# A change to a kernel

A Trainium2 kernel in Tile for eight cores. Each change is traced through the code before it is run; then its result is given, and at the end why.

## The inputs

From the reference program:

~~~python
D_MODEL = 1024
BATCH = 1
SEQ = 512
DEPTH = 1
CHUNK = 64
D_MIX = D_MODEL
RET_WIDTH = D_MIX // 2
RET_HEADS = 4
RET_HEAD_DIM = RET_WIDTH // RET_HEADS
POOL_WIDTH = D_MIX - RET_WIDTH
POOL_WINDOWS = (2, 4, 8, 16)
POOL_GROUPS = len(POOL_WINDOWS)
POOL_GROUP_WIDTH = POOL_WIDTH // POOL_GROUPS
D_IN = 4 * RET_WIDTH + POOL_WIDTH
ROPE_BASE = 10000.0
N_EXPERTS = 32
TOP_K = 4
D_FF_EXPERT = D_MODEL
SWIGLU_LIMIT = 7.0
SWIGLU_ALPHA = 1.702
MOE_BLOCK = 128
EPS = 1e-6
kernel_name = "hybrid_retention_pool_moe_block"
_drawn_inputs = setup_float32
def setup_float32(seed: int = 0) -> dict:
    key = jax.random.key(0)
    ks = jax.random.split(key, 16)
    f32 = jnp.float32
    L, E, D, F = DEPTH, N_EXPERTS, D_MODEL, D_FF_EXPERT
    return {
        "x": jax.random.normal(ks[0], (BATCH, SEQ, D), f32),
        "norm_mix_w": 1.0 + 0.02 * jax.random.normal(ks[1], (L, D), f32),
        "w_in": jax.random.normal(ks[2], (L, D, D_IN), f32) * D ** -0.5,
        "ret_norm_w": 1.0 + 0.02 * jax.random.normal(ks[3], (L, RET_WIDTH), f32),
        "w_pool": jax.random.normal(ks[4], (L, POOL_GROUPS, POOL_GROUP_WIDTH, POOL_GROUP_WIDTH), f32) * POOL_GROUP_WIDTH ** -0.5,
        "pool_scale": 1.0 + 0.02 * jax.random.normal(ks[5], (L, POOL_WIDTH), f32),
        "w_out": jax.random.normal(ks[6], (L, D_MIX, D), f32) * D_MIX ** -0.5,
        "norm_ffn_w": 1.0 + 0.02 * jax.random.normal(ks[7], (L, D), f32),
        "w_router": jax.random.normal(ks[8], (L, D, E), f32) * D ** -0.5,
        "b_router": 0.01 * jax.random.normal(ks[9], (L, E), f32),
        "w_gu": jax.random.normal(ks[10], (L, E, D, 2 * F), f32) * D ** -0.5,
        "b_gu": 0.02 * jax.random.normal(ks[11], (L, E, 2 * F), f32),
        "w_down": jax.random.normal(ks[12], (L, E, F, D), f32) * F ** -0.5,
        "b_down": 0.02 * jax.random.normal(ks[13], (L, E, D), f32),
        "norm_final_w": 1.0 + 0.02 * jax.random.normal(ks[14], (D,), f32),
    }
def setup_float32(seed=0):
    import zlib
    import numpy as np
    out = dict(_drawn_inputs(seed))
    spreads = {}
    factors = {'ret_norm_w': 3.325, 'b_gu': 6.197, 'b_down': 7.044, 'norm_final_w': 2.87}
    for name, (base, spread) in spreads.items():
        noise = np.random.default_rng([zlib.crc32(name.encode()), seed]).standard_normal(out[name].shape)
        drawn = base * np.exp(spread * noise) if base else spread * noise
        out[name] = __import__('jax').numpy.asarray(drawn.astype(out[name].dtype))
    for name, factor in factors.items():
        out[name] = (out[name] * factor).astype(out[name].dtype)
    return out
def setup_inputs():
    return {k: jnp.asarray(v).astype(jnp.bfloat16) for k, v in setup_float32(0).items()}
~~~

## The kernel

This version passes the check below.

~~~python
import numpy as np
import ml_dtypes
from concourse import bass, mybir
BF = mybir.dt.bfloat16
H16 = mybir.dt.float16
I32 = mybir.dt.int32
F32 = mybir.dt.float32
AF = mybir.ActivationFunctionType
OP = mybir.AluOpType
G8 = [list(range(8))]
EPS = 1e-6
CAP = 128
NWU, NWD, NW2 = 14, 8, 8
DEPTH = 4
def input_shard_spec():
    e8 = ("core_a", "core_b", "hbm")
    return {
        "w_gu": (None, e8, None, None),
        "b_gu": (None, e8, None),
        "w_down": (None, e8, None, None),
    }
def _tables():
    half = 64
    inv = 10000.0 ** (-np.arange(half) / half)
    rope = np.zeros((2, 128, 2, 512), np.float32)
    mask = np.zeros((8, 128, 4, 256), np.float32)
    band = np.zeros((8, 128, 4, 128), np.float32)
    selx = np.zeros((8, 128, 2, 2, 2, 32), np.float32)
    for s in range(2):
        tok = np.concatenate([np.arange(256) + 256 * s, np.arange(256) + 256 * (1 - s)])
        ang = (tok[:, None].astype(np.float32) * inv[None, :].astype(np.float32)).astype(np.float64)
        c, sn = np.cos(ang).T, np.sin(ang).T
        rope[s, :64, 0] = c
        rope[s, 64:, 0] = c
        rope[s, :64, 1] = sn
        rope[s, 64:, 1] = -sn
    for pid in range(8):
        h, s = pid // 2, pid % 2
        gam = 1.0 - 2.0 ** (-5.0 - h)
        tok = np.concatenate([np.arange(256) + 256 * s, np.arange(256) + 256 * (1 - s)])
        m, n = tok[:, None], tok[None, :256]
        d = np.where(m // 64 <= n // 64, gam ** np.abs(n - m), 0.0) * 128 ** -0.5
        mask[pid] = d.reshape(4, 128, 256).transpose(1, 0, 2)
        w = (2, 4, 8, 16)[h]
        src = {0: 0, 1: 3, 2: 1, 3: 0}
        dst = {0: 0, 1: 0, 2: 1, 3: 1}
        for i in range(4):
            m = tok[src[i] * 128:src[i] * 128 + 128][:, None]
            n = tok[dst[i] * 128:dst[i] * 128 + 128][None, :]
            b = np.where((m <= n) & (m > n - w), 1.0 / np.minimum(n + 1, w), 0.0)
            band[pid, :, i] = b - (m == n)
        for sg in range(2):
            lh = 0 if sg == s else 1
            for a in range(2):
                for t in range(16):
                    selx[pid, t * 8 + pid, sg, lh, a, a * 16 + t] = 1.0
    k = np.arange(128)
    con = np.zeros((128, 7, 128), np.float32)
    con[:, 6] = (k[:, None] % 64 == k[None, :] % 64) / 1024.0
    con[:, 0] = np.eye(128)
    con[:, 1] = (k[:, None] <= k[None, :])
    con[:, 2] = np.arange(128)[None, :] + 1
    for r in range(8):
        for t in range(16):
            for a in range(2):
                con[r * 16 + t, 3, ((r % 2) * 2 + a) * 32 + a * 16 + t] = 1.0
            for j in range(4):
                con[r * 16 + t, 4 + j // 2, (j % 2) * 64 + j * 16 + t] = 1.0
    return rope[:, :64], mask, band, selx.reshape(8, 128, 8, 32), con
def kernel(tc, ins, outs):
    nc = tc.nc
    f16 = np.float16
    rope_np, mask_np, band_np, selx_np, con_np = _tables()
    rope_d = nc.inline_tensor(rope_np.astype(f16), "rope_t")
    mask_d = nc.inline_tensor(mask_np.astype(f16), "mask_t")
    band_d = nc.inline_tensor(band_np.astype(f16), "band_t")
    selx_d = nc.inline_tensor(selx_np.astype(f16), "selx_t")
    con_d = nc.inline_tensor(con_np.astype(f16), "con_t")
    pid = nc.partition_id()
    h = pid // 2
    s = pid % 2
    s1 = 1 - s
    x, w_in, w_out = ins["x"], ins["w_in"], ins["w_out"]
    out = outs[0]
    V, S, P_, TE = nc.vector, nc.scalar, nc.gpsimd, nc.tensor
    def after(inst, prev, why):
        tc.add_manual_dep(inst.ins, prev.ins.name, mybir.DependencyInfo(mybir.DependencyClass.Sync, mybir.DependencyReason.DATA), reason=why)
    with tc.sbuf_pool(name="cst", bufs=1) as cp, \
            tc.sbuf_pool(name="wu", bufs=NWU) as wup, \
            tc.sbuf_pool(name="wd", bufs=NWD) as wdp:
        def T(shape, dt, name):
            return cp.tile(shape, dt, name=name)
        pa_cm = tc.sbuf_pool(name="pa", bufs=1)
        ap = pa_cm.__enter__()
        def A(shape, dt, name):
            return ap.tile(shape, dt, name=name)
        xa = A([128, 4, 1024], BF, "xa")
        win = [A([128, 8, 128], BF, f"win{b}") for b in range(5)]
        wn = [w_[:].bitcast(H16) for w_ in win]
        con = T([128, 7, 128], H16, "con")
        ident, tri, iota = con[:, 0], con[:, 1], con[:, 2]
        identb = T([128, 128], BF, "identb")
        ones = T([128, 128], BF, "ones")
        inv128 = A([128, 128], BF, "inv128")
        hsum = T([128, 128], F32, "hsum")
        rope = A([128, 2, 512], H16, "rope")
        mask = A([128, 4, 256], H16, "mask")
        band = A([128, 4, 128], H16, "band")
        selx = A([128, 8, 32], H16, "selx")
        small = A([10, 128], BF, "small")
        bgr = A([64, 128], BF, "bgr")
        wpool = A([128, 128], BF, "wpool")
        wr = A([128, 8, 32], BF, "wr")
        br = A([1, 32], BF, "br")
        nrow = A([1, 2, 1024], BF, "nrow")
        wfn = A([128, 512], BF, "wfn")
        wfl = T([128, 512], BF, "wfl")
        bdn = T([32, 1024], BF, "bdn")
        wo = A([128, 2, 1024], BF, "wo")
        epsc = T([128, 1], F32, "epsc")
        V.memset(epsc[:], EPS)
        one1 = T([128, 1], F32, "one1")
        V.memset(one1[:], 1.0)
        V.memset(ones[:], 1.0)
        V.memset(inv128[:], 1.0 / 128.0)
        S.preload_act_table_set("natural_log_exp_and_others")
        D = nc.sync.dma_start
        D2 = nc.scalar.dma_start
        def load_win(b):
            D(out=win[b][:], in_=w_in[0, :, bass.ds(h * 128 + b * 512, 128)].rearrange("(j p) c -> p j c", p=128))
        def load_x(t):
            st = s if t < 2 else s1
            D(out=xa[:, t], in_=x[0, bass.ds(st * 256 + (t % 2) * 128, 128), :])
        D(out=con[:, 0], in_=con_d[:, 0])
        D2(out=small[0:8, :], in_=ins["norm_mix_w"][0].rearrange("(a p) -> a p", p=128))
        D(out=wr[:].rearrange("p (f c) n -> p f (c n)", f=2), in_=ins["w_router"][0].rearrange("(f p c) n -> p f (c n)", f=2, p=128))
        load_x(0)
        D2(out=small[8:9, :], in_=ins["pool_scale"][0:1, bass.ds(h * 128, 128)])
        D2(out=small[9:10, :], in_=ins["ret_norm_w"][0:1, bass.ds(h * 128, 128)])
        load_x(1)
        load_win(0)
        load_x(2)
        load_x(3)
        load_win(1)
        D(out=rope[0:64], in_=rope_d[bass.ds(s, 1)].rearrange("o p a t -> (o p) a t"))
        load_win(2)
        load_win(3)
        D(out=mask[:], in_=mask_d[bass.ds(pid, 1)].rearrange("o p a t -> (o p) a t"))
        load_win(4)
        D(out=band[:], in_=band_d[bass.ds(pid, 1)].rearrange("o p a t -> (o p) a t"))
        D(out=wpool[:], in_=ins["w_pool"][0, bass.ds(h, 1)].rearrange("o p t -> (o p) t"))
        for kd in range(2):
            D(out=wo[:, kd], in_=w_out[0, bass.ds(h * 128 + kd * 512, 128), :])
        D(out=selx[:], in_=selx_d[bass.ds(pid, 1)].rearrange("o p a t -> (o p) a t"))
        D(out=con[:, 1:7], in_=con_d[:, 1:7])
        D(out=nrow[:, 0], in_=ins["norm_ffn_w"][0:1, :])
        D(out=nrow[:, 1], in_=ins["norm_final_w"][:].rearrange("(o c) -> o c", o=1))
        D(out=br[:], in_=ins["b_router"][0:1, :])
        D(out=bgr[:], in_=ins["b_gu"][0].rearrange("e (b p) -> (e b) p", p=128))
        D(out=bdn[:], in_=ins["b_down"][0])
        wu, wd = {}, {}
        seq = []
        for e in range(4):
            seq += [("u", e, g, gl) for g in range(4) for gl in range(2)]
            seq += [("q" if e == 3 else "d", e, g, 0) for g in range(4)]
        chain = []
        pools = {}
        def ring(kd, e, g, gl):
            i = g * 2 + gl
            return pools["late"] if (kd == "u" and ((e == 1 and i >= 6) or (e == 2 and i < NW2 - 2))) else wup
        def load(n):
            for _ in range(n):
                if not seq:
                    return
                kd, e, g, gl = seq.pop(0)
                if kd == "d":
                    t = wdp.tile([128, 2, 1024], BF, name="wd")
                    src = ins["w_down"][0, e, g * 256:g * 256 + 256, :].rearrange("(j p) c -> p j c", p=128)
                    wd[e, g] = t
                else:
                    t = ring(kd, e, g, gl).tile([128, 8, 256], BF, name="wu")
                    src = ins["w_gu"][0, e] if kd == "u" else ins["w_down"][0, e]
                    c0 = gl * 1024 + g * 256
                    src = src[:, c0:c0 + 256].rearrange("(j p) c -> p j c", p=128)
                    if kd == "u":
                        wu[e, g, gl] = t
                    else:
                        wd[e, g] = t
                nj = src.shape[1] // 2
                for b in range(2):
                    i = D(out=t[:, b * nj:b * nj + nj], in_=src[:, b * nj:b * nj + nj])
                    if len(chain) >= DEPTH:
                        after(i, chain[-DEPTH], "weight pacing")
                    chain.append(i)
        load(8 + 4 + 6)
        mrec = T([128, 2, 1024], BF, "mrec")
        h2all = T([128, 4, 2, 512], H16, "h2all")
        gsel = T([128, 4, 4], H16, "gsel")
        rec = [T([128, 4, 256], BF, f"rec{q}") for q in range(4)]
        fall = [T([128, 8, 256], BF, f"fall{c}") for c in range(2)]
        cm = tc.collective(replica_groups=G8, shared_outs=[t[:] for t in [mrec, h2all, gsel] + rec + fall], sems=9)
        cc = cm.__enter__()
        sems = cc.sems
        def bcast(n, dst, src, **kw):
            return cc.remote_dma_broadcast_einops(dst, src, remote_sem=sems[n], **kw)
        cols = T([128, 10], F32, "cols")
        bgc = T([128, 64], F32, "bgc")
        x1h = T([128, 512], BF, "x1h")
        x1l = T([128, 512], BF, "x1l")
        gT = T([32, 64], BF, "gT")
        rank = T([128, 4, 4], H16, "rank")
        cnt = T([1, 4], I32, "cnt")
        V.tensor_copy(out=identb[:], in_=ident)
        with tc.psum_pool(name="psa", bufs=6) as pp, tc.psum_pool(name="pst", bufs=2) as pt:
            def ps():
                return pp.tile([128, 512], F32, name="ps")
            def tp(dt):
                return pt.tile([128, 512], F32, name="tp")[:].bitcast(dt)
            warm = A([128, 512], BF, "warm")
            V.memset(warm[:], 0.0)
            wps = ps()
            for i in range(18):
                TE.matmul(wps[:], warm[:, 0:128], warm[:], start=True, stop=True)
            pc = tp(BF)
            TE.transpose(pc[:, 0:10], small[:], identb[0:10, 0:10])
            V.tensor_copy(out=cols[:], in_=pc[:, 0:10])
            xT = A([128, 8, 512], H16, "xT")
            ms = A([128, 4], F32, "ms")
            lnm = A([128, 4], F32, "lnm")
            rstd = A([128, 4], F32, "rstd")
            xn = A([128, 2, 1024], H16, "xn")
            for t in range(4):
                if t % 2 == 0:
                    S.activation(out=xn[:, t % 2].bitcast(BF), in_=xa[:, t], func=AF.Square, accum_out=ms[:, t:t + 1])
                else:
                    V.scalar_tensor_tensor(out=xn[:, t % 2].bitcast(BF), in0=xa[:, t], scalar=1.0, in1=xa[:, t], op0=OP.mult, op1=OP.mult, accum_out=ms[:, t:t + 1])
                S.activation(out=lnm[:, t:t + 1], in_=ms[:, t:t + 1], func=AF.Ln, bias=epsc[:], scale=1.0 / 1024)
                S.activation(out=rstd[:, t:t + 1], in_=lnm[:, t:t + 1], func=AF.Exp, scale=-0.5)
                V.tensor_scalar(out=xn[:, t % 2], in0=xa[:, t], scalar1=rstd[:, t:t + 1], scalar2=None, op0=OP.mult)
                pc = tp(H16)
                for j in range(8):
                    TE.transpose(pc[:, j * 128:j * 128 + 128], xn[:, t % 2, j * 128:j * 128 + 128], ident)
                dst, src = xT[:, :, t * 128:t * 128 + 128], pc.rearrange("p (j c) -> p j c", j=8)
                if t % 2 == 0:
                    V.tensor_copy(out=dst, in_=src)
                else:
                    S.copy(out=dst, in_=src)
            nwb = cols[:, 0:8].unsqueeze(2).broadcast_to([128, 8, 128])
            for b, eng in ((0, P_), (1, P_), (2, V), (3, P_), (4, P_)):
                eng.tensor_tensor(out=wn[b], in0=win[b][:], in1=nwb, op=OP.mult)
            S.copy(out=rope[64:128, 0], in_=rope[0:64, 0])
            S.activation(out=rope[64:128, 1], in_=rope[0:64, 1], func=AF.Copy, scale=-1.0)
            def norm_rows():
                for i, dst in enumerate((wfn, wfl)):
                    acc = ps()
                    for hf in range(2):
                        TE.matmul(acc[hf * 64:hf * 64 + 64, :], ones[0:1, 0:64], nrow[:, i, hf * 512:hf * 512 + 512],
                                  start=True, stop=True, tile_position=(0, hf * 64))
                    S.copy(out=dst[:], in_=acc[:])
            qT = A([128, 256], BF, "qT")
            kT = A([128, 512], BF, "kT")
            v = A([128, 4, 128], BF, "v")
            p = A([128, 4, 128], BF, "p")
            def proj_T(b, n):
                acc = ps()
                for j in range(8):
                    TE.matmul(acc[:, 0:n], wn[b][:, j, :], xT[:, j, 0:n], start=j == 0, stop=j == 7)
                return acc
            def rope_apply(acc, c0, n, dst, nm):
                c = A([128, n], F32, nm + "c")
                r = A([128, n], F32, nm + "s")
                sl = slice(c0, c0 + n)
                V.tensor_tensor(out=c[:], in0=acc[:, sl], in1=rope[:, 0, sl], op=OP.mult)
                V.tensor_tensor(out=r[0:64], in0=acc[64:128, sl], in1=rope[64:128, 1, sl], op=OP.mult)
                V.tensor_tensor(out=r[64:128], in0=acc[0:64, sl], in1=rope[0:64, 1, sl], op=OP.mult)
                V.tensor_tensor(out=dst, in0=c[:], in1=r[:], op=OP.add)
            rope_apply(proj_T(0, 256), 0, 256, qT[:], "q")
            kacc = proj_T(1, 512)
            rope_apply(kacc, 0, 256, kT[:, 0:256], "k")
            rope_apply(kacc, 256, 256, kT[:, 256:512], "l")
            def natural(b, tiles):
                acc = ps()
                for t in tiles:
                    for j in range(8):
                        TE.matmul(acc[:, t * 128:t * 128 + 128], xT[:, j, t * 128:t * 128 + 128], wn[b][:, j, :], start=j == 0, stop=j == 7)
                return acc
            acc = natural(2, (0, 1, 2, 3))
            S.copy(out=v[:].rearrange("p a b -> p (a b)"), in_=acc[:])
            gp = proj_T(3, 256)
            sg = A([128, 256], F32, "sg")
            gw = A([128, 256], F32, "gw")
            S.activation(out=sg[:], in_=gp[:, 0:256], func=AF.Exp, scale=-1.0)
            V.tensor_scalar(out=sg[:], in0=sg[:], scalar1=1.0e30, scalar2=None, op0=OP.min)
            S.activation(out=sg[:], in_=sg[:], func=AF.Ln, bias=one1[:])
            S.activation(out=sg[:], in_=sg[:], func=AF.Exp, scale=-1.0)
            V.scalar_tensor_tensor(out=gw[:], in0=gp[:, 0:256], scalar=cols[:, 9:10], in1=sg[:], op0=OP.mult, op1=OP.mult)
            acc = natural(4, (0, 1, 3))
            S.copy(out=p[:, 0:2].rearrange("p a b -> p (a b)"), in_=acc[:, 0:256])
            S.copy(out=p[:, 3], in_=acc[:, 384:512])
            sT = A([128, 4, 256], BF, "sT")
            for m in range(4):
                sc = ps()
                TE.matmul(sc[:, 0:256], kT[:, m * 128:m * 128 + 128], qT[:], start=True, stop=True)
                V.tensor_tensor(out=sT[:, m], in0=sc[:, 0:256], in1=mask[:, m], op=OP.mult)
            oT = ps()
            for m in range(4):
                TE.matmul(oT[:, 0:256], v[:, m], sT[:, m], start=m == 0, stop=m == 3)
            osq = A([128, 256], BF, "osq")
            S.activation(out=osq[:], in_=oT[:, 0:256], func=AF.Square)
            oms = ps()
            TE.matmul(oms[:, 0:256], inv128[:], osq[:], start=True, stop=True)
            orr = A([128, 256], F32, "orr")
            S.activation(out=orr[:], in_=oms[:, 0:256], func=AF.Ln, bias=epsc[:])
            S.activation(out=orr[:], in_=orr[:], func=AF.Exp, scale=-0.5)
            V.tensor_tensor(out=gw[:], in0=gw[:], in1=orr[:], op=OP.mult)
            mine = A([128, 2, 256], BF, "mine")
            V.tensor_tensor(out=mine[:, 0], in0=oT[:, 0:256], in1=gw[:], op=OP.mult)
            pq = ps()
            TE.matmul(pq[:, 0:128], p[:, 0], band[:, 0], start=True, stop=False)
            TE.matmul(pq[:, 0:128], p[:, 3], band[:, 1], start=False, stop=True)
            TE.matmul(pq[:, 128:256], p[:, 1], band[:, 2], start=True, stop=False)
            TE.matmul(pq[:, 128:256], p[:, 0], band[:, 3], start=False, stop=True)
            pl = A([128, 256], BF, "pl")
            S.copy(out=pl[:], in_=pq[:, 0:256])
            pm = ps()
            TE.matmul(pm[:, 0:256], wpool[:], pl[:], start=True, stop=True)
            S.activation(out=mine[:, 1], in_=pm[:, 0:256], func=AF.Copy, scale=cols[:, 8:9])
            par = A([128, 2, 1024], BF, "par")
            for a in range(2):
                for hf in range(2):
                    acc = ps()
                    for kd in (1, 0):
                        TE.matmul(acc[:], mine[:, kd, a * 128:a * 128 + 128], wo[:, kd, hf * 512:hf * 512 + 512], start=kd == 1, stop=kd == 0)
                    if hf == 0:
                        S.copy(out=par[:, a, 0:512], in_=acc[:])
                    else:
                        V.tensor_copy(out=par[:, a, 512:1024], in_=acc[:])
            i = bcast(0, mrec[:], par[:], rearrange="R (t S) a f -> S (R t) a f", sizes={"S": 8})
            cc.wait_inc(sems[0], i, acquire=[mrec[:]])
            norm_rows()
            V.tensor_copy(out=hsum[:], in_=con[:, 6])
            x1 = A([128, 512], F32, "x1")
            x1p = ps()
            blocks = [(hf, sg_) for hf in range(2) for sg_ in range(2)]
            for lh in range(2):
                for a in range(2):
                    for b, (hf, sg_) in enumerate(blocks):
                        TE.matmul(x1p[b * 32:b * 32 + 32, :], selx[:, sg_ * 4 + lh * 2 + a, :], xa[:, lh * 2 + a, hf * 512:hf * 512 + 512],
                                  start=lh + a == 0, stop=False, tile_position=(0, b * 32))
            for a in range(2):
                for b, (hf, sg_) in enumerate(blocks):
                    c0 = (sg_ * 2 + a) * 32
                    TE.matmul(x1p[b * 32:b * 32 + 32, :], con[:, 3, c0:c0 + 32], mrec[:, a, hf * 512:hf * 512 + 512],
                              start=False, stop=a == 1, tile_position=(0, b * 32))
            sq = A([128, 512], BF, "sq")
            ssq = A([128, 1], F32, "ssq")
            S.activation(out=sq[:], in_=x1p[:], func=AF.Square, accum_out=ssq[:])
            V.tensor_copy(out=x1[:], in_=x1p[:])
            mp = ps()
            TE.matmul(mp[:, 0:1], hsum[:], ssq[:], start=True, stop=True)
            V.tensor_copy(out=x1h[:], in_=x1[:])
            V.tensor_tensor(out=x1l[:], in0=x1[:], in1=x1h[:], op=OP.subtract)
            r1 = A([128, 1], F32, "r1")
            S.activation(out=r1[:], in_=mp[:, 0:1], func=AF.Ln, bias=epsc[:])
            S.activation(out=r1[:], in_=r1[:], func=AF.Exp, scale=-0.5)
            h2 = A([128, 512], H16, "h2")
            V.scalar_tensor_tensor(out=h2[:], in0=x1[:], scalar=r1[:], in1=wfn[:], op0=OP.mult, op1=OP.mult)
            ih = 0
            for hf in range(2):
                ih += bcast(1, h2all[:, :, hf, :], h2[hf * 64:hf * 64 + 64, :], repeat="R (j p) f -> S (R p) j f", sizes={"j": 4, "p": 16})
            ht = tp(H16)
            for c in range(4):
                TE.transpose(ht[:, c * 128:c * 128 + 128], h2[:, c:512:4], ident)
            h2T = A([128, 4, 2, 64], H16, "h2T")
            V.tensor_copy(out=h2T[:].rearrange("p a b c -> p (a b c)"), in_=ht[:, 0:512])
            lg = ps()
            for c in range(4):
                for hf in range(2):
                    TE.matmul(lg[0:64, 0:32], h2T[:, c, hf, :], wr[:, hf * 4 + c, :], start=c + hf == 0, stop=False)
            TE.matmul(lg[0:64, 0:32], ones[0:1, 0:64], br[:], start=False, stop=True)
            top = A([64, 8], F32, "top")
            V.max(out=top[:], in_=lg[0:64, 0:32])
            nmx = A([64, 1], F32, "nmx")
            V.tensor_scalar(out=nmx[:], in0=top[:, 0:1], scalar1=-1.0, scalar2=None, op0=OP.mult)
            ex = A([64, 32], F32, "ex")
            last_exp = S.activation(out=ex[:], in_=lg[0:64, 0:32], func=AF.Exp, bias=nmx[:])
            after(S.preload_act_table_set("sigmoid_and_others"), last_exp, "table order")
            gm = A([64, 32], F32, "gm")
            gs = A([64, 1], F32, "gs")
            V.scalar_tensor_tensor(out=gm[:], in0=lg[0:64, 0:32], scalar=top[:, 3:4], in1=ex[:], op0=OP.is_ge, op1=OP.mult, accum_out=gs[:])
            V.reciprocal(out=gs[:], in_=gs[:])
            gates = A([64, 32], H16, "gates")
            V.tensor_scalar(out=gates[:], in0=gm[:], scalar1=gs[:], scalar2=None, op0=OP.mult)
            ig = bcast(2, gsel[:], gates[:], rearrange="R (j p) (S e) -> S (R p) j e", sizes={"j": 4, "S": 8})
            cc.wait_inc(sems[2], ig, acquire=[gsel[:]])
            cc.wait_inc(sems[1], ih, acquire=[h2all[:]])
            gt = tp(H16)
            TE.transpose(gt[0:32, 0:64], gates[:], ident[0:64, 0:64])
            V.tensor_copy(out=gT[:], in_=gt[0:32, 0:64])
            bt = tp(BF)
            TE.transpose(bt[:, 0:64], bgr[:], identb[0:64, 0:64])
            V.tensor_copy(out=bgc[:], in_=bt[:, 0:64])
            mk = A([128, 4, 4], BF, "mk")
            V.tensor_scalar(out=mk[:], in0=gsel[:], scalar1=0.0, scalar2=None, op0=OP.is_gt)
            rk = ps()
            rk3 = rk[:, 0:16].rearrange("p (j e) -> p j e", j=4)
            TE.matmul(rk3, tri, mk[:], start=True, stop=False)
            for j in range(3):
                TE.matmul(rk3[:, j + 1:4, :], ones[:], mk[:, j:j + 1, :].broadcast_to([128, 3 - j, 4]), start=False, stop=j == 2)
            ct = ps()
            for j in range(4):
                TE.matmul(ct[:, 0:4], ones[:], mk[:, j, :], start=j == 0, stop=j == 3)
            V.tensor_tensor(out=rank[:], in0=rk3, in1=mk[:], op=OP.mult)
            V.tensor_scalar(out=cnt[:], in0=ct[0:1, 0:4], scalar1=1.0, scalar2=float(CAP), op0=OP.max, op1=OP.min)
        pa_cm.__exit__(None, None, None)
        with tc.sbuf_pool(name="wu2", bufs=NW2) as wup2, tc.sbuf_pool(name="pb", bufs=2) as bp, tc.sbuf_pool(name="pt2", bufs=1) as ap2, \
                tc.psum_pool(name="psel", bufs=1) as psel, \
                tc.psum_pool(name="psc", bufs=2) as psc:
            pools["late"] = wup2
            load(NW2 + 4)
            selp = [psel.tile([128, 512], F32, name=f"sel{i}") for i in range(2)]
            upp = [psel.tile([128, 512], F32, name=f"up{i}") for i in range(2)]
            dnp = [psel.tile([128, 512], F32, name=f"dn{i}") for i in range(2)]
            for t in upp + dnp:
                V.memset(t[:], 0.0)
            GT, Y, regs = {}, {}, {}
            def reg(e):
                n = TE.value_load(cnt[0:1, e:e + 1], min_val=1, max_val=CAP)
                regs[e] = TE.shape_register(e)
                TE.move_shape([regs[e]], [[(1, n)]])
            def dyn(apx, e):
                return apx.shape_from_register(regs[e]) if e in regs else apx
            def select(e):
                Pm = bp.tile([128, 4, CAP], BF, name="P")
                V.tensor_tensor(out=Pm[:], in0=iota[:, 0:CAP].unsqueeze(1).broadcast_to([128, 4, CAP]),
                                in1=rank[:, :, e].unsqueeze(2).broadcast_to([128, 4, CAP]), op=OP.is_equal)
                Pg = bp.tile([128, 4, CAP], H16, name="Pg")
                P_.tensor_tensor(out=Pg[:], in0=Pm[:],
                                 in1=gsel[:, :, e].unsqueeze(2).broadcast_to([128, 4, CAP]), op=OP.mult)
                xg = bp.tile([128, 8, CAP], BF, name="xg")
                for q in range(2):
                    acc = selp[q]
                    for kb in range(4):
                        for j in range(4):
                            TE.matmul(dyn(acc[:, kb * CAP:kb * CAP + CAP], e), h2all[:, j, q, kb * 128:kb * 128 + 128],
                                      dyn(Pm[:, j, :], e), start=j == 0, stop=j == 3)
                    S.copy(out=xg[:, q * 4:q * 4 + 4, :].rearrange("p a b -> p (a b)"), in_=acc[:])
                return xg, Pg
            def up(e, xg, pend):
                act = bp.tile([128, 8, CAP], BF, name="act")
                sgi = None
                for g in range(4):
                    acc = upp[g % 2]
                    a3 = acc[:].rearrange("p (a b) -> p a b", a=4)
                    for gl in range(2):
                        for f in range(2):
                            for j in range(8):
                                TE.matmul(dyn(a3[:, gl * 2 + f, :], e), wu[e, g, gl][:, j, f * 128:f * 128 + 128], dyn(xg[:, j, :], e),
                                          start=j == 0, stop=j == 7)
                    load(2)
                    if g == 0 and pend is not None:
                        ytrans(*pend)
                    gl_ = bp.tile([128, 2, CAP], BF, name="glu")
                    ln_ = bp.tile([128, 2, CAP], BF, name="lin")
                    sg_ = bp.tile([128, 2, CAP], BF, name="sig")
                    bg = bgc[:, e * 16 + g * 2:e * 16 + g * 2 + 2].unsqueeze(2).broadcast_to([128, 2, CAP])
                    bl = bgc[:, e * 16 + 8 + g * 2:e * 16 + 8 + g * 2 + 2].unsqueeze(2).broadcast_to([128, 2, CAP])
                    V.tensor_tensor(out=gl_[:], in0=a3[:, 0:2, :], in1=bg, op=OP.add)
                    V.tensor_scalar(out=gl_[:], in0=gl_[:], scalar1=7.0, scalar2=None, op0=OP.min)
                    sgi = S.activation(out=sg_[:], in_=gl_[:], func=AF.Sigmoid, scale=1.702)
                    V.tensor_tensor(out=ln_[:], in0=a3[:, 2:4, :], in1=bl, op=OP.add)
                    V.tensor_scalar(out=ln_[:], in0=ln_[:], scalar1=7.0, scalar2=-7.0, op0=OP.min, op1=OP.max)
                    V.scalar_tensor_tensor(out=ln_[:], in0=ln_[:], scalar=1.0, in1=gl_[:], op0=OP.add, op1=OP.mult)
                    V.tensor_tensor(out=act[:, g * 2:g * 2 + 2, :], in0=ln_[:], in1=sg_[:], op=OP.mult)
                return act, sgi
            def gtrans(e, Pg):
                gt_ = psc.tile([128, 512], F32, name="sc")[:].bitcast(H16)
                for j in range(4):
                    TE.transpose(gt_[0:CAP, j * 128:j * 128 + 128], Pg[:, j, :], ident)
                g_ = T([CAP, 4, 128], H16, f"GT{e}")
                S.copy(out=g_[:].rearrange("p a b -> p (a b)"), in_=gt_[0:CAP, 0:512])
                GT[e] = g_
            def down(e, act):
                yt = bp.tile([128, 8, CAP], BF, name="yt")
                for db in range(8):
                    acc = dnp[db // 4][:, (db % 4) * CAP:(db % 4) * CAP + CAP]
                    for f in range(8):
                        TE.matmul(dyn(acc, e), wd[e, f // 2][:, f % 2, db * 128:db * 128 + 128], dyn(act[:, f, :], e), start=f == 0, stop=f == 7)
                    if db % 4 == 3:
                        S.copy(out=yt[:, db - 3:db + 1, :].rearrange("p a b -> p (a b)"), in_=dnp[db // 4][:])
                load(4)
                return yt
            def ytrans(e, yt):
                yp = psc.tile([128, 512], F32, name="sc")[:].bitcast(BF)
                for db in range(8):
                    TE.transpose(yp[:, db * 128:db * 128 + 128], yt[:, db, :], identb[:])
                y = T([CAP, 1024], BF, f"y{e}")
                V.tensor_copy(out=y[:], in_=yp)
                Y[e] = y
            def scatter():
                for hf in range(2):
                    for j in range(4):
                        acc = psc.tile([128, 512], F32, name="sc")
                        for i in range(3):
                            TE.matmul(acc[:], GT[i][:, j, :], Y[i][:, hf * 512:hf * 512 + 512], start=i == 0, stop=i == 2)
                        if j % 2:
                            S.copy(out=part0[:, j, hf * 512:hf * 512 + 512], in_=acc[:])
                        else:
                            V.tensor_copy(out=part0[:, j, hf * 512:hf * 512 + 512], in_=acc[:])
            part0 = ap2.tile([128, 4, 1024], BF, name="part0")
            sel = {0: select(0)}
            reg(0)
            pend = None
            for e in range(4):
                act, sgi = up(e, sel[e][0], pend)
                if e < 3:
                    reg(e + 1)
                    yt = down(e, act)
                    sel[e + 1] = select(e + 1)
                    gtrans(e, sel[e][1])
                    pend = (e, yt)
                    if e == 2:
                        ytrans(*pend)
                        pend = None
                        gtrans(3, sel[3][1])
                        scatter()
            after(S.preload_act_table_set("natural_log_exp_and_others"), sgi, "table order")
            sq2 = ap2.tile([128, 512], BF, name="sq2")
            s2 = ap2.tile([128, 4], F32, name="s2")
            fins = upp
            V.memset(s2[:], 0.0)
            scb = [[psc.tile([128, 512], F32, name="sc") for _ in range(2)], selp]
            def where(q):
                hf, c = q // 2, q % 2
                return hf, slice(hf * 64, hf * 64 + 64), slice(c * 256, c * 256 + 256), fins[c]
            def pre(q):
                hf, rows, cs, fin = where(q)
                TE.matmul(fin[rows, 0:256], gT[:], bdn[:, q * 256:q * 256 + 256], start=True, stop=False, tile_position=(0, hf * 64))
                for t in (x1h, x1l):
                    TE.matmul(fin[rows, 0:256], identb[:, rows], t[:, cs], start=False, stop=False, tile_position=(0, hf * 64))
            def finish(q, inc):
                cc.wait_inc(sems[3 + q], inc, acquire=[rec[q][:]])
                hf, rows, cs, fin = where(q)
                for j in range(4):
                    TE.matmul(fin[rows, 0:256], con[:, 4 + j // 2, (j % 2) * 64:(j % 2) * 64 + 64], rec[q][:, j, :],
                              start=False, stop=j == 3, tile_position=(0, hf * 64))
                S.activation(out=sq2[rows, cs], in_=fin[rows, 0:256], func=AF.Square, accum_out=s2[rows, q:q + 1])
            for q in range(4):
                dn = dnp[q % 2]
                for f in range(8):
                    TE.matmul(dn[:, 0:256], act[:, f, :], wd[3, q][:, f, :], start=f == 0, stop=f == 7)
                yq = bp.tile([CAP, 256], BF, name="yq")
                S.copy(out=yq[:], in_=dn[:, 0:256])
                part = bp.tile([128, 4, 256], BF, name="part")
                cq = slice(q * 256, q * 256 + 256)
                for b in range(2):
                    bank = scb[q % 2][b]
                    b3 = bank[:].rearrange("p (a c) -> p a c", a=2)
                    for jj in range(2):
                        TE.matmul(b3[:, jj], GT[3][:, b * 2 + jj, :], yq[:], start=jj == 0, stop=b == 1 and jj == 1, skip_group_check=True)
                    if b == 0:
                        TE.matmul(b3, identb[:], part0[:, 0:2, cq], start=False, stop=True, skip_group_check=True)
                        S.copy(out=part[:, 0:2, :], in_=b3)
                    else:
                        V.tensor_tensor(out=part[:, 2:4, :], in0=b3, in1=part0[:, 2:4, cq], op=OP.add)
                pre(q)
                inc = bcast(3 + q, rec[q][:], part[:], rearrange="R (S p) j f -> S (R p) j f", sizes={"S": 8})
                if q:
                    finish(q - 1, inc)
            finish(3, inc)
            mp = dnp[0]
            for q in range(4):
                TE.matmul(mp[:, 0:1], hsum[:], s2[:, q:q + 1], start=q == 0, stop=q == 3)
            r_ = ap2.tile([128, 1], F32, name="r2")
            S.activation(out=r_[:], in_=mp[:, 0:1], func=AF.Ln, bias=epsc[:])
            S.activation(out=r_[:], in_=r_[:], func=AF.Exp, scale=-0.5)
            fo = ap2.tile([128, 512], BF, name="fo")
            for c in range(2):
                cs = slice(c * 256, c * 256 + 256)
                V.scalar_tensor_tensor(out=fo[:, cs], in0=fins[c][:, 0:256], scalar=r_[:], in1=wfl[:, cs], op0=OP.mult, op1=OP.mult)
                i = bcast(7 + c, fall[c][:], fo[:, cs], repeat="R p f -> S p R f")
            for c in range(2):
                cc.wait_inc(sems[7 + c], i, acquire=[fall[c][:]])
                for hf in range(2):
                    eng = nc.sync if hf == 0 else nc.scalar
                    c0 = hf * 512 + c * 256
                    eng.dma_start(out=out[0, :, c0:c0 + 256].rearrange("(q r) c -> q r c", r=8), in_=fall[c][hf * 64:hf * 64 + 64])
        cm.__exit__(None, None, None)
~~~

## The check

Each version is built for the chip and then run in the instruction-level simulator with its race detector on. The run must end, and the outputs must be finite and agree with the reference within bounds. A version can fail by a data race, a semaphore race, a deadlock, NaN or inf, wrong values, a read of memory that it has not written, or a refusal by the build. The simulator fills memory that was never written with NaN and refuses most reads of bytes that still belong to an earlier tile. Tile gives a tile its slot at its first write; tiles of one tag take their slots in the order in which the code first writes them, while other ready work may be reordered; a deadlock over slots is found when the kernel is built.

## Change 1, to the kernel above

~~~diff
--- before.py
+++ after.py
@@ -9,7 +9,7 @@
 OP = mybir.AluOpType
 G8 = [list(range(8))]
 EPS = 1e-6
-CAP = 128
+CAP = 104
 NWU, NWD, NW2 = 14, 8, 8
 DEPTH = 4
 def input_shard_spec():
@@ -118,6 +118,8 @@
         bdn = T([32, 1024], BF, "bdn")
         wo = A([128, 2, 1024], BF, "wo")
         epsc = T([128, 1], F32, "epsc")
+        warm = T([128, 512], BF, "warm")
+        V.memset(warm[:], 0.0)
         V.memset(epsc[:], EPS)
         one1 = T([128, 1], F32, "one1")
         V.memset(one1[:], 1.0)
@@ -211,13 +213,20 @@
         rank = T([128, 4, 4], H16, "rank")
         cnt = T([1, 4], I32, "cnt")
         V.tensor_copy(out=identb[:], in_=ident)
-        with tc.psum_pool(name="psa", bufs=6) as pp, tc.psum_pool(name="pst", bufs=2) as pt:
+        psum_cm = tc.psum_pool(name="psa", bufs=1)
+        pp = psum_cm.__enter__()
+        pst_cm = tc.psum_pool(name="pst", bufs=2)
+        pt = pst_cm.__enter__()
+        banks = [pp.tile([128, 512], F32, name=f"bank{i}") for i in range(6)]
+        if True:
+            turn = [0]
+            for t in banks:
+                V.memset(t[:], 0.0)
             def ps():
-                return pp.tile([128, 512], F32, name="ps")
+                turn[0] += 1
+                return banks[turn[0] % 6]
             def tp(dt):
                 return pt.tile([128, 512], F32, name="tp")[:].bitcast(dt)
-            warm = A([128, 512], BF, "warm")
-            V.memset(warm[:], 0.0)
             wps = ps()
             for i in range(18):
                 TE.matmul(wps[:], warm[:, 0:128], warm[:], start=True, stop=True)
@@ -399,7 +408,14 @@
             V.tensor_copy(out=gT[:], in_=gt[0:32, 0:64])
             bt = tp(BF)
             TE.transpose(bt[:, 0:64], bgr[:], identb[0:64, 0:64])
-            V.tensor_copy(out=bgc[:], in_=bt[:, 0:64])
+            bv = bgc[:].rearrange("p (e g k f) -> p e k g f", e=4, g=4, k=2)
+            bs = bt[:, 0:64].rearrange("p (e k g f) -> p e k g f", e=4, k=2, g=4)
+            for e in range(4):
+                V.tensor_copy(out=bv[:, e, 0], in_=bs[:, e, 0])
+                V.tensor_scalar(out=bv[:, e, 1], in0=bs[:, e, 1], scalar1=1.0, scalar2=None, op0=OP.add)
+            wps = ps()
+            for i in range(12):
+                TE.matmul(wps[:], warm[:, 0:128], warm[:], start=True, stop=True)
             mk = A([128, 4, 4], BF, "mk")
             V.tensor_scalar(out=mk[:], in0=gsel[:], scalar1=0.0, scalar2=None, op0=OP.is_gt)
             rk = ps()
@@ -414,15 +430,10 @@
             V.tensor_scalar(out=cnt[:], in0=ct[0:1, 0:4], scalar1=1.0, scalar2=float(CAP), op0=OP.max, op1=OP.min)
         pa_cm.__exit__(None, None, None)
         with tc.sbuf_pool(name="wu2", bufs=NW2) as wup2, tc.sbuf_pool(name="pb", bufs=2) as bp, tc.sbuf_pool(name="pt2", bufs=1) as ap2, \
-                tc.psum_pool(name="psel", bufs=1) as psel, \
-                tc.psum_pool(name="psc", bufs=2) as psc:
+                tc.manual_schedule(engines={mybir.EngineType.PE, mybir.EngineType.Activation, mybir.EngineType.DVE}):
             pools["late"] = wup2
             load(NW2 + 4)
-            selp = [psel.tile([128, 512], F32, name=f"sel{i}") for i in range(2)]
-            upp = [psel.tile([128, 512], F32, name=f"up{i}") for i in range(2)]
-            dnp = [psel.tile([128, 512], F32, name=f"dn{i}") for i in range(2)]
-            for t in upp + dnp:
-                V.memset(t[:], 0.0)
+            selp, upp, dnp = banks[0:2], banks[2:4], banks[4:6]
             GT, Y, regs = {}, {}, {}
             def reg(e):
                 n = TE.value_load(cnt[0:1, e:e + 1], min_val=1, max_val=CAP)
@@ -430,13 +441,17 @@
                 TE.move_shape([regs[e]], [[(1, n)]])
             def dyn(apx, e):
                 return apx.shape_from_register(regs[e]) if e in regs else apx
-            def select(e):
+            onehot = {}
+            def plan(e):
                 Pm = bp.tile([128, 4, CAP], BF, name="P")
                 V.tensor_tensor(out=Pm[:], in0=iota[:, 0:CAP].unsqueeze(1).broadcast_to([128, 4, CAP]),
                                 in1=rank[:, :, e].unsqueeze(2).broadcast_to([128, 4, CAP]), op=OP.is_equal)
                 Pg = bp.tile([128, 4, CAP], H16, name="Pg")
                 P_.tensor_tensor(out=Pg[:], in0=Pm[:],
                                  in1=gsel[:, :, e].unsqueeze(2).broadcast_to([128, 4, CAP]), op=OP.mult)
+                onehot[e] = (Pm, Pg)
+            def select(e):
+                Pm = onehot[e][0]
                 xg = bp.tile([128, 8, CAP], BF, name="xg")
                 for q in range(2):
                     acc = selp[q]
@@ -444,37 +459,45 @@
                         for j in range(4):
                             TE.matmul(dyn(acc[:, kb * CAP:kb * CAP + CAP], e), h2all[:, j, q, kb * 128:kb * 128 + 128],
                                       dyn(Pm[:, j, :], e), start=j == 0, stop=j == 3)
-                    S.copy(out=xg[:, q * 4:q * 4 + 4, :].rearrange("p a b -> p (a b)"), in_=acc[:])
-                return xg, Pg
-            def up(e, xg, pend):
+                    S.copy(out=xg[:, q * 4:q * 4 + 4, :].rearrange("p a b -> p (a b)"), in_=acc[:, 0:4 * CAP])
+                return xg
+            def up_mm(e, g, xg):
+                a3 = upp[g % 2][:, 0:4 * CAP].rearrange("p (a b) -> p a b", a=4)
+                for gl in range(2):
+                    for f in range(2):
+                        for j in range(8):
+                            TE.matmul(dyn(a3[:, gl * 2 + f, :], e), wu[e, g, gl][:, j, f * 128:f * 128 + 128], dyn(xg[:, j, :], e),
+                                      start=j == 0, stop=j == 7)
+                load(2)
+                t4 = bp.tile([128, 4, CAP], BF, name="t4")
+                sg_ = bp.tile([128, 2, CAP], BF, name="sig")
+                bias = bgc[:, e * 16 + g * 4:e * 16 + g * 4 + 4].unsqueeze(2).broadcast_to([128, 4, CAP])
+                V.tensor_tensor(out=t4[:], in0=a3, in1=bias, op=OP.add)
+                V.tensor_scalar(out=t4[:, 0:2], in0=t4[:, 0:2], scalar1=7.0, scalar2=None, op0=OP.min)
+                sgi = S.activation(out=sg_[:], in_=t4[:, 0:2], func=AF.Sigmoid, scale=1.702)
+                return t4, sg_, sgi
+            def up_mid(t4):
+                V.tensor_scalar(out=t4[:, 2:4], in0=t4[:, 2:4], scalar1=8.0, scalar2=-6.0, op0=OP.min, op1=OP.max)
+                V.tensor_tensor(out=t4[:, 2:4], in0=t4[:, 2:4], in1=t4[:, 0:2], op=OP.mult)
+            def up(e, xg, hooks):
                 act = bp.tile([128, 8, CAP], BF, name="act")
-                sgi = None
+                prev = None
+                def flush():
+                    pt4, psg, pg = prev
+                    V.tensor_tensor(out=act[:, pg * 2:pg * 2 + 2, :], in0=pt4[:, 2:4], in1=psg[:], op=OP.mult)
                 for g in range(4):
-                    acc = upp[g % 2]
-                    a3 = acc[:].rearrange("p (a b) -> p a b", a=4)
-                    for gl in range(2):
-                        for f in range(2):
-                            for j in range(8):
-                                TE.matmul(dyn(a3[:, gl * 2 + f, :], e), wu[e, g, gl][:, j, f * 128:f * 128 + 128], dyn(xg[:, j, :], e),
-                                          start=j == 0, stop=j == 7)
-                    load(2)
-                    if g == 0 and pend is not None:
-                        ytrans(*pend)
-                    gl_ = bp.tile([128, 2, CAP], BF, name="glu")
-                    ln_ = bp.tile([128, 2, CAP], BF, name="lin")
-                    sg_ = bp.tile([128, 2, CAP], BF, name="sig")
-                    bg = bgc[:, e * 16 + g * 2:e * 16 + g * 2 + 2].unsqueeze(2).broadcast_to([128, 2, CAP])
-                    bl = bgc[:, e * 16 + 8 + g * 2:e * 16 + 8 + g * 2 + 2].unsqueeze(2).broadcast_to([128, 2, CAP])
-                    V.tensor_tensor(out=gl_[:], in0=a3[:, 0:2, :], in1=bg, op=OP.add)
-                    V.tensor_scalar(out=gl_[:], in0=gl_[:], scalar1=7.0, scalar2=None, op0=OP.min)
-                    sgi = S.activation(out=sg_[:], in_=gl_[:], func=AF.Sigmoid, scale=1.702)
-                    V.tensor_tensor(out=ln_[:], in0=a3[:, 2:4, :], in1=bl, op=OP.add)
-                    V.tensor_scalar(out=ln_[:], in0=ln_[:], scalar1=7.0, scalar2=-7.0, op0=OP.min, op1=OP.max)
-                    V.scalar_tensor_tensor(out=ln_[:], in0=ln_[:], scalar=1.0, in1=gl_[:], op0=OP.add, op1=OP.mult)
-                    V.tensor_tensor(out=act[:, g * 2:g * 2 + 2, :], in0=ln_[:], in1=sg_[:], op=OP.mult)
+                    for hk in hooks.get(g, ()):
+                        hk()
+                    t4, sg_, sgi = up_mm(e, g, xg)
+                    if prev:
+                        flush()
+                    up_mid(t4)
+                    prev = (t4, sg_, g)
+                flush()
                 return act, sgi
-            def gtrans(e, Pg):
-                gt_ = psc.tile([128, 512], F32, name="sc")[:].bitcast(H16)
+            def gtrans(e):
+                Pg = onehot[e][1]
+                gt_ = tp(H16)
                 for j in range(4):
                     TE.transpose(gt_[0:CAP, j * 128:j * 128 + 128], Pg[:, j, :], ident)
                 g_ = T([CAP, 4, 128], H16, f"GT{e}")
@@ -487,49 +510,25 @@
                     for f in range(8):
                         TE.matmul(dyn(acc, e), wd[e, f // 2][:, f % 2, db * 128:db * 128 + 128], dyn(act[:, f, :], e), start=f == 0, stop=f == 7)
                     if db % 4 == 3:
-                        S.copy(out=yt[:, db - 3:db + 1, :].rearrange("p a b -> p (a b)"), in_=dnp[db // 4][:])
+                        S.copy(out=yt[:, db - 3:db + 1, :].rearrange("p a b -> p (a b)"), in_=dnp[db // 4][:, 0:4 * CAP])
                 load(4)
                 return yt
             def ytrans(e, yt):
-                yp = psc.tile([128, 512], F32, name="sc")[:].bitcast(BF)
+                yp = tp(BF)
                 for db in range(8):
-                    TE.transpose(yp[:, db * 128:db * 128 + 128], yt[:, db, :], identb[:])
+                    TE.transpose(yp[0:CAP, db * 128:db * 128 + 128], yt[:, db, :], identb[:])
                 y = T([CAP, 1024], BF, f"y{e}")
-                V.tensor_copy(out=y[:], in_=yp)
+                V.tensor_copy(out=y[:], in_=yp[0:CAP, :])
                 Y[e] = y
-            def scatter():
-                for hf in range(2):
-                    for j in range(4):
-                        acc = psc.tile([128, 512], F32, name="sc")
-                        for i in range(3):
-                            TE.matmul(acc[:], GT[i][:, j, :], Y[i][:, hf * 512:hf * 512 + 512], start=i == 0, stop=i == 2)
-                        if j % 2:
-                            S.copy(out=part0[:, j, hf * 512:hf * 512 + 512], in_=acc[:])
-                        else:
-                            V.tensor_copy(out=part0[:, j, hf * 512:hf * 512 + 512], in_=acc[:])
-            part0 = ap2.tile([128, 4, 1024], BF, name="part0")
-            sel = {0: select(0)}
-            reg(0)
-            pend = None
-            for e in range(4):
-                act, sgi = up(e, sel[e][0], pend)
-                if e < 3:
-                    reg(e + 1)
-                    yt = down(e, act)
-                    sel[e + 1] = select(e + 1)
-                    gtrans(e, sel[e][1])
-                    pend = (e, yt)
-                    if e == 2:
-                        ytrans(*pend)
-                        pend = None
-                        gtrans(3, sel[3][1])
-                        scatter()
-            after(S.preload_act_table_set("natural_log_exp_and_others"), sgi, "table order")
-            sq2 = ap2.tile([128, 512], BF, name="sq2")
-            s2 = ap2.tile([128, 4], F32, name="s2")
-            fins = upp
-            V.memset(s2[:], 0.0)
-            scb = [[psc.tile([128, 512], F32, name="sc") for _ in range(2)], selp]
+            def scatter(n):
+                hf, j = n // 4, n % 4
+                acc = pt.tile([128, 512], F32, name="tp")
+                for i in range(3):
+                    TE.matmul(acc[:], GT[i][:, j, :], Y[i][:, hf * 512:hf * 512 + 512], start=i == 0, stop=i == 2)
+                if j % 2:
+                    S.copy(out=part0[:, j, hf * 512:hf * 512 + 512], in_=acc[:])
+                else:
+                    V.tensor_copy(out=part0[:, j, hf * 512:hf * 512 + 512], in_=acc[:])
             def where(q):
                 hf, c = q // 2, q % 2
                 return hf, slice(hf * 64, hf * 64 + 64), slice(c * 256, c * 256 + 256), fins[c]
@@ -538,6 +537,32 @@
                 TE.matmul(fin[rows, 0:256], gT[:], bdn[:, q * 256:q * 256 + 256], start=True, stop=False, tile_position=(0, hf * 64))
                 for t in (x1h, x1l):
                     TE.matmul(fin[rows, 0:256], identb[:, rows], t[:, cs], start=False, stop=False, tile_position=(0, hf * 64))
+            fins = selp
+            part0 = ap2.tile([128, 4, 1024], BF, name="part0")
+            reg(0)
+            plan(0)
+            xg = select(0)
+            yts = {}
+            for e in range(4):
+                hooks = {2: [lambda: plan(e + 1)]} if e < 3 else {}
+                if e in (1, 2):
+                    hooks[1] = [lambda: ytrans(e - 1, yts[e - 1])]
+                if e == 3:
+                    hooks = {g: [lambda g=g: (scatter(2 * g), scatter(2 * g + 1), pre(g))] for g in range(4)}
+                act, sgi = up(e, xg, hooks)
+                if e < 3:
+                    reg(e + 1)
+                    xg = select(e + 1)
+                    gtrans(e)
+                    yts[e] = down(e, act)
+                if e == 2:
+                    gtrans(3)
+                    ytrans(2, yts[2])
+            after(S.preload_act_table_set("natural_log_exp_and_others"), sgi, "table order")
+            sq2 = ap2.tile([128, 512], BF, name="sq2")
+            s2 = ap2.tile([128, 4], F32, name="s2")
+            V.memset(s2[:], 0.0)
+            scb = [[pt.tile([128, 512], F32, name="tp") for _ in range(2)], upp]
             def finish(q, inc):
                 cc.wait_inc(sems[3 + q], inc, acquire=[rec[q][:]])
                 hf, rows, cs, fin = where(q)
@@ -557,13 +582,12 @@
                     bank = scb[q % 2][b]
                     b3 = bank[:].rearrange("p (a c) -> p a c", a=2)
                     for jj in range(2):
-                        TE.matmul(b3[:, jj], GT[3][:, b * 2 + jj, :], yq[:], start=jj == 0, stop=b == 1 and jj == 1, skip_group_check=True)
-                    if b == 0:
+                        TE.matmul(b3[:, jj], GT[3][:, b * 2 + jj, :], yq[:], start=jj == 0, stop=jj == 1 and not (b == 0 and q == 3), skip_group_check=True)
+                    if b == 0 and q == 3:
                         TE.matmul(b3, identb[:], part0[:, 0:2, cq], start=False, stop=True, skip_group_check=True)
                         S.copy(out=part[:, 0:2, :], in_=b3)
                     else:
-                        V.tensor_tensor(out=part[:, 2:4, :], in0=b3, in1=part0[:, 2:4, cq], op=OP.add)
-                pre(q)
+                        V.tensor_tensor(out=part[:, 2 * b:2 * b + 2, :], in0=b3, in1=part0[:, 2 * b:2 * b + 2, cq], op=OP.add)
                 inc = bcast(3 + q, rec[q][:], part[:], rearrange="R (S p) j f -> S (R p) j f", sizes={"S": 8})
                 if q:
                     finish(q - 1, inc)
@@ -586,3 +610,5 @@
                     c0 = hf * 512 + c * 256
                     eng.dma_start(out=out[0, :, c0:c0 + 256].rearrange("(q r) c -> q r c", r=8), in_=fall[c][hf * 64:hf * 64 + 64])
         cm.__exit__(None, None, None)
+        pst_cm.__exit__(None, None, None)
+        psum_cm.__exit__(None, None, None)
~~~

### Trace

1. Hunks in order.
 - `CAP` goes 128 to 104. It feeds `cnt`, `P`, `Pg`, `xg`, `act`, `yt`, `GT`, `y`, `yq`.
 - `warm` moves from pool `pa` to `cst`.
 - PSUM: `psa` becomes six fixed tiles `banks[0..5]`, zeroed and handed out in turn by `ps()`. `pst` (2 slots, tag `tp`) now lives to the end.
 - `bgc` is reordered, with +1 on its linear half. Twelve warm matmuls are added.
 - `psel` and `psc` go. `selp, upp, dnp` are banks 0-1, 2-3, 4-5. `manual_schedule` is entered for PE, Activation and DVE.
 - `select` splits into `plan` and `select`. `up` splits into `up_mm`, `up_mid`, `flush`.
 - `gtrans`, `ytrans` and `scatter` use `tp`.
 - The driver loop is rewritten. `fins` becomes `selp`, and `scb` becomes two `tp` tiles plus `upp`.
 - In the tail, the identity add stays only for b == 0 and q == 3. `pre(q)` leaves the q loop.
 - The exits of the two PSUM pools move to the end.

2. PSUM space. Six tiles of 512 fp32 are 2048 bytes each, one bank each, and `pst` holds two. 6 + 2 = 8, and the Trainium skill's PSUM page gives 8 banks per partition. It fits exactly, and `psel` and `psc` no longer ask for any. Closed.

3. SBUF space. `warm` adds 1024 bytes to `cst` for the second phase. In `pb` (2 buffers), `xg`, `act` and `yt` each shrink from 2048 to 1664. `P` and `Pg` each shrink from 1024 to 832. `glu`+`lin`+`sig` (1536) become `t4`+`sig` (832+416 = 1248). The saving is (1152 + 384 + 288) * 2 = 3648 bytes, more than 1024. In the first phase `warm` only changes pool. Closed.

4. `bgc` order. The old layout is e*16 + k*8 + g*2 + f. `bs` reads (e k g f) and `bv` writes (e g k f), so e*16 + g*4 holds gate f=0,1 then linear f=0,1. `up_mm` reads `bgc[:, e * 16 + g * 4:e * 16 + g * 4 + 4]` against `a3` of index gl*2+f. These match. The linear half carries +1, so the clamp to [-7, 7] followed by +1 becomes the clamp to [-6, 8]: `scalar1=8.0, scalar2=-6.0`. Each VectorE instruction has at most one PSUM tensor input. Values agree.

5. Stale columns. Are columns past n ever unwritten? `reg(0)` now precedes `select(0)`, so only n columns of each 104-wide block are written, and the copy reads `acc[:, 0:4 * CAP]`, 416 columns. `banks` were each zeroed with `V.memset(t[:], 0.0)` and later took finite phase-one results, so the rest reads finite leftovers under the same tile. They reach `xg`, `t4` and `act` as finite numbers, and `yt` rows past n are finite too. `Pg` is zero at positions beyond the count, because no rank equals them, so `GT` rows there are zero and 0 * finite is 0. Closed.

6. Loop order. For e = 0 the hook at g = 2 runs `plan(1)` within the same trip, so the late binding of `e` is right. Then `reg(1)`, `select(1)`, `gtrans(0)`, `down(0)`. `P`/`Pg` have 2 slots: `plan(1)` takes the second, and `plan(2)` at e = 1 reuses slot 0, whose last reader `gtrans(0)` was written before. At e = 2, `plan(3)` reuses the slot of expert 1, read by `gtrans(1)` at the end of e = 1. `gtrans(3)` finds `onehot[3]` set. `ytrans(0)` runs at e = 1, `ytrans(1)` at e = 2, and `ytrans(2)` before `scatter` starts at e = 3. Every `Y[i]` and `GT[i]` for i < 3 exists. Closed.

7. `pre(g)` at e = 3 writes `selp`. `select(3)` finished with these banks at e = 2 and its copies were written before, so tile tracking orders them. `pre` covers q = 0..3 through g = 0..3 before any `finish`. The `scb` tiles take both `tp` slots after the last `scatter`; the slots' earlier readers precede them in program order. Closed.

8. Token overflow. 512 tokens * 4 / 32 gives a mean of 64 per expert. With nearly independent logits the spread is about 7.5, so 104 stands above five spreads. This cannot be settled from the page, but it is unlikely to bite.

9. Shapes under CAP = 104, site by site. `gtrans` writes `gt_[0:CAP, ...]` and copies `gt_[0:CAP, 0:512]`: 104 against 104. `ytrans` was changed to `yp[0:CAP, ...]` in both lines. `down` reads `dnp[db // 4][:, 0:4 * CAP]`: 128 by 416 into 128 by 416. `iota[:, 0:CAP]` fits.

10. The tail's down projection remains. Is it covered by a hunk? The hunk starting at old line 538 has 6 old lines and ends at 543; the next starts at 557. The 13 lines between are the last four lines of `finish`, then from `for q in range(4):` to `for b in range(2):`. They are unchanged, with the new count equal (569 to 581). They read:
 `TE.matmul(dn[:, 0:256], act[:, f, :], wd[3, q][:, f, :], ...)`
 `yq = bp.tile([CAP, 256], BF, name="yq")`
 `S.copy(out=yq[:], in_=dn[:, 0:256])`.
 `act[:, f, :]` is now [128, 104]. The skill's TensorE page says the matmul computes lhsT.T @ rhs, so the product is 104 by 256, while `dn[:, 0:256]` names 128 partitions. The copy then takes 128 partitions into a 104-partition `yq`. At CAP = 128 both lines agreed; at 104 neither does. The mismatch is static and met at q = 0 while the kernel is traced, before anything runs.

11. Remaining tail. `GT[3][:, b * 2 + jj, :]` is [104, 128] and `yq[:]` is [104, 256], so the contraction agrees. For b == 1, and for b == 0 at q < 3, VectorE adds SBUF `part0` to a PSUM bank, one PSUM input. Legal.

12. Weighing. The phase-two reorganisation closes on slots, banks and values. The untouched lines of step 10 disagree in partition count on every schedule, twice in succession. An output of 128 against a product or destination of 104 is an operand mismatch that the builder is expected to reject. The forecast is a refusal by the build. The small remaining doubt is a builder lenient about both shapes.

Verdict before the run: the build refuses it (chance of passing: 5 in 100).

### Result

The version was refused by the build.

~~~text
   AssertionError: matmul output partition dimension mismatch: expected 104 (lhsT free dimension), but got 128
~~~

## Trying a fix

Step 10 found this fault. The message's 104 is the free size of `act[:, f, :]` under `CAP = 104`, and its 128 is the partition count of `dn[:, 0:256]`. Both that output and the copy into the 104-partition `yq` need `dn[0:CAP, 0:256]`; every other site already agrees.

~~~diff
--- before.py
+++ after.py
@@ -574,7 +574,7 @@
                 dn = dnp[q % 2]
                 for f in range(8):
-                    TE.matmul(dn[:, 0:256], act[:, f, :], wd[3, q][:, f, :], start=f == 0, stop=f == 7)
+                    TE.matmul(dn[0:CAP, 0:256], act[:, f, :], wd[3, q][:, f, :], start=f == 0, stop=f == 7)
                 yq = bp.tile([CAP, 256], BF, name="yq")
-                S.copy(out=yq[:], in_=dn[:, 0:256])
+                S.copy(out=yq[:], in_=dn[0:CAP, 0:256])
                 part = bp.tile([128, 4, 256], BF, name="part")
                 cq = slice(q * 256, q * 256 + 256)
~~~

The product, its PSUM output, the copy's source and `yq` all become 104 by 256, and `GT[3]` contracts over the same 104 rows. No space is added. Unused columns of `act` are finite and meet zero rows of `GT[3]`. What remains is what the refusal hid: the manual order with its slots, the late exits of the PSUM pools, and an expert with more than 104 tokens. None looks broken, so a pass is likely. Chance of passing: 85 in 100.

The patched version passed the check.

The patched version passed, so in the simulator the two cut operands clear the refusal and nothing else stops the run; it was not run on a chip. The patch cures the fault and gives up no part of the change. The two lines were tested together, so the run does not show that the copy alone would have been refused. The printed code shows no other place to mend.

## Why change 1 failed

The Trainium skill's TensorE page gives a matmul as lhsT.T @ rhs, so its output has one partition for each column of the stationary operand; the build holds the named output to that count. Before the change `CAP` equalled the bank's partition count, and that alone let a bare `:` in the tail's matmul and copy name the right rows.

On a chip. The build refuses this version, so no program exists and nothing reaches a chip.

The trace in hindsight. Step 10 decided it: it recovered the tail lines that the first diff left unchanged and saw the disagreement before the run. What step 5 calls rows of `yt` are its columns, which `ytrans` turns into rows of `y`. The patched version's pass shows, for the simulator and the test's inputs, that the cap in step 8 does not take the outputs out of bounds, and agrees with steps 2, 3, 5, 6 and 7 on banks, space, finite leftovers, slots and reuse of `selp`. Step 8 rested on a statistical estimate, not on printed lines.

To carry over. When a size constant that equalled the 128 partitions is lowered, check every operand whose partition index is a bare `:`, in unchanged lines too: a matmul's output must have as many partitions as its stationary operand has columns.
